# A change to a kernel

A Trainium2 kernel in raw Bass. Each change is traced through the code before it is run; then its result is given, and at the end why.

## The inputs

From the reference program:

~~~python
D_MODEL = 1024
BATCH = 1
SEQ = 256
DEPTH = 1
HEAD_DIM = 64
N_MOBA_HEADS = 6
N_DIL_HEADS = 6
N_MEM_HEADS = 4
N_MEM = 256
MOBA_BLOCK = 256
MOBA_TOPK = 3
MOBA_QCHUNK = 128
DIL_PATTERNS = ((128, 1), (512, 4), (2048, 16))
DIL_BLOCK = 128
D_FF = 2816
CONV_WIDTH = 3
ROPE_THETA = 10000.0
EPS = 1e-6
N_BRANCHES = 3
MOBA_W = N_MOBA_HEADS * HEAD_DIM
DIL_W = N_DIL_HEADS * HEAD_DIM
MEM_W = N_MEM_HEADS * HEAD_DIM
IN_COLS = 3 * MOBA_W + 3 * DIL_W + MEM_W + N_BRANCHES * D_MODEL
DEPTH_2 = 2
CHUNK = 64
Q_BLOCK = 128
LN_EPS = 1e-5
DEEPNORM_ALPHA = (2 * DEPTH_2) ** 0.25
DEEPNORM_BETA = (8 * DEPTH_2) ** -0.25
FFN_RES = 0.5
H_A = 8
HD_A = 64
ROT_A = HD_A // 4
ROPE_THETA_2 = 500000.0
A_W = H_A * 2 * HD_A
H_B = 16
P_B = 64
D_INNER = H_B * P_B
G_B = 2
N_B = 128
CONV_B = 4
CONV_DIM = D_INNER + 2 * G_B * N_B
H_C = 16
HD_C = 64
C_W = H_C * HD_C
N_BRANCH = 3
BR_W = 1024
_SEGMENTS = (A_W, A_W, A_W, D_INNER, CONV_DIM, H_B, C_W, C_W, C_W, N_BRANCH * D_MODEL)
def setup_inputs(seed=0):
    out = dict(first_inputs(seed))
    for name, value in second_inputs(seed + 1).items():
        if name != "x":
            out[name + "_2"] = value
    return out
def setup_inputs(seed=0):
    import zlib
    import numpy as np
    out = dict(_drawn_inputs(seed))
    spreads = {}
    factors = {'mix_norm_g': 8.0,
     'mem_norm_g': 8.0,
     'moba_q_norm_g': 8.0,
     'moba_k_norm_g': 8.0,
     'dil_q_norm_g': 8.0,
     'dil_k_norm_g': 8.0,
     'mem_q_norm_g': 8.0,
     'mem_k_norm_g': 8.0,
     'ffn_norm_g': 3.871,
     'ffn_conv_b': 7.688,
     'gate_bias_2': 8.0,
     'diff_lambda_2': 6.242,
     'diff_subln_g_2': 33.284,
     'ssm_conv_b_2': 8.0,
     'ssm_A_log_2': 27.856,
     'ssm_D_2': 29.426,
     'ssm_norm_g_2': 26.473}
    for name, (base, spread) in spreads.items():
        noise = np.random.default_rng([zlib.crc32(name.encode()), seed]).standard_normal(out[name].shape)
        drawn = base * np.exp(spread * noise) if base else spread * noise
        out[name] = jnp.asarray(drawn.astype(out[name].dtype))
    for name, factor in factors.items():
        out[name] = (out[name] * factor).astype(out[name].dtype)
    return out
~~~

## The kernel

This version passes the check below. Parts that the changes do not touch are left out, as marked.

~~~python
from contextlib import ExitStack
import numpy as np
import concourse.bass as bass
from concourse import mybir
ALU = mybir.AluOpType
ACT = mybir.ActivationFunctionType
F32 = mybir.dt.float32
F32R = mybir.dt.float32r
I32 = mybir.dt.int32
AX_X = mybir.AxisListType.X
P = 128
D = 1024
TOK = 256
# ... lines 14 to 17 left out
FFC = KF // 2
HD = 64
BANK = 512
# ... lines 21 to 44 left out
NH = 16
DH = 8
N_XBC = 12
CAUS = 384
CONST = {}
# ... lines 50 to 53 left out
    CONST[_name] = (_at, _at + _n)
    _at += _n
CONST_ALL = _at
CONST_W = CONST["moba_far"][0]
# ... lines 58 to 141 left out
def woven(chunks, beats, first, rate, end):
    steps, done, halves, prev = [], 0, 0, None
    for n, c in enumerate(chunks):
        for part in range(PARTS):
# ... lines 146 to 155 left out
            if prev is not None:
                steps.append(("drain", prev, part))
        prev = c
    return steps + [("drain", prev, part) for part in range(PARTS)], beats[done:]
def split_later(steps):
    order, moved = list(steps), set()
    for i in range(len(order) - 1):
        if order[i][0] == "split" and i not in moved and order[i + 1][0] not in ("half", "drain", "split"):
# ... lines 164 to 176 left out
def plan_layer(plan):
    def a(name, n, pair, evacs=1, w="w_mix_in_2", act="xT"):
        return Chunk(name, n, "A", [(w, h, MIX.get(name, 0) + n * BANK) for h in range(2)], act, pair, evacs)
    def b(name, n, pair, w="w_mix_in_2", act="xT"):
        return Chunk(name, n, "B", [(w, None, MIX.get(name, 0) + n * BANK + h * TOK) for h in range(2)], act, pair)
# ... lines 182 to 187 left out
    mix = [plan.chunk(j[0](j[1], j[2], i % 2, *j[3:]), i == 0) for i, j in enumerate(jobs)]
    for r, act in enumerate(("oAT", "oBT", "oCT")):
# ... lines 190 to 197 left out
def mixer_steps(mix, end):
# ... lines 199 to 202 left out
    beats += [[("turn_oa", 0), ("turn_oa", 1)], [("turn_oa", 2), ("turn_oa", 3)], [("cb", 0), ("cb", 1)]]
    for p in range(NH // 2 + 1):
        beats += [([("sout", p - 1)] if p else []) + ([("sdecay", p)] if p < NH // 2 else []), []]
# ... lines 206 to 211 stand in the diff
    steps, rest = woven(mix, beats, 7, RATE2, end)
    assert not rest
    steps.insert(steps.index(("half", mix[6], 0, 0)), ("dt",))
    for name, h in (("cum_rows", 0), ("cum_cols", 1)):
        steps.insert(steps.index(("half", mix[7], h, 0)), (name,))
# ... lines 217 to 220 left out
    for n in range(2):
        before(("drain", qc[n], 0), ("kscore", NH // 4 * n))
        before(("drain", kc[n], 0), ("kscore", NH // 4 * n))
        before(("drain", vc[n], 0), ("kout", NH // 4 * n))
    before(("drain", [c for c in mix if c.name == "va"][1], 0), ("dout", 0))
    before(("drain", [c for c in mix if c.name == "xbc"][2], 3), ("turn_xs", 0))
    before(("dout", 2 * DH - 1), ("drain", z[0], 1))
    before(("drain", z[0], 1), ("sout", 0))
    before(("drain", z[1], 1), ("sout", NH // 4))
    before(("sout", NH // 2 - 1), ("drain", branch[0], 0))
    for b, last in ((0, ("turn_oa", 3)), (2, ("bsplit", 1)), (4, ("osplit", NH // 2 - 1))):
        before(last, ("half", branch[b], 0, 0))
    return steps
def program(nc, ins, out, decay_rows):
# ... lines 235 to 238 left out
    out1 = plan.out(Chunk("out1", n, "A", [("w_out", h, n * BANK) for h in range(2)], "mT", n) for n in range(2))
# ... lines 240 to 244 left out
    for step, chunk, part in (("angles", 0, 1), ("rotations", 0, 3), ("memory", 3, 1)):
        steps1.insert(steps1.index(("half", head1[chunk], part // HALVES, part % HALVES)) - 1, (step,))
    mixed = [mixer_steps(mix, out2[0].slot0 + HIGHS) for _, mix, out2, _ in layers]
    ctx = ExitStack()
    with ctx:
        def sb(name, shape, dt=F32):
            return ctx.enter_context(nc.sbuf_tensor(name, shape, dt))
        def sem(name):
            return ctx.enter_context(nc.semaphore(name))
        def both(name, shape):
            with nc.sbuf_tensor(name, shape, F32) as plain:
                pass
# ... lines 257 to 263 stand in the diff
        wide, wide_r = both("wide", [P, 24, TOK])
        tok, tok_r = both("tok", [P, 3 * T * D])
        qT, qT_r = both("qT", [P, KD, TOK])
        kT, kT_r = both("kT", [P, KD, TOK])
        xbc, xbc_r = both("xbc", [P, N_XBC, TOK])
        qcT, qcT_r = both("qcT", [P, KD, TOK])
        kcT, kcT_r = both("kcT", [P, KD, TOK])
        vc_, vc_r = both("vc", [P, T * D])
# ... lines 272 to 282 left out
        mT_lo, zT_lo = (feats_of(tok_r[:, i * T * D:(i + 1) * T * D]) for i in (1, 2))
        h2, h2_lo, h2_hi = feats_of(tok[:, 0:KF * TOK]), feats_of(tok_r[:, 0:KF * TOK]), wide_r[:, 0:KF, :]
        o1T = feats_of(vc_[:, :])
        memT = wide[:, 16:24, :]
        acts = {"xT": (xT_hi, xT_lo), "memT": (xbc_r[:, 0:KD, :], wide_r[:, 16:24, :]), "o1T": (xbc_r[:, 0:KD, :], feats_of(vc_r[:, :])),
                "oAT": (kT_r, qT_r), "oBT": (xbc_r[:, 0:KD, :], zT_lo), "oCT": (kcT_r, qcT_r), "mT": (xT_hi, mT_lo)}
        const1 = xbc[:, KD:KD + 3, :].rearrange("p a n -> p (a n)")
# ... lines 290 to 296 stand in the diff
        wt = sb("wt", [P, 2, BANK])
        lmat, cbm = (tok[:, i * 2 * CAUS:(i + 1) * 2 * CAUS].rearrange("p (a n) -> p a n", a=2) for i in range(2))
        flat = lambda a: a.rearrange("p a n -> p (a n)")
        stage_raw = [flat(kT[:, :, :]), vc_[:, :]]
# ... lines 301 to 303 left out
        soft4 = tok[:, 0:4 * CAUS].rearrange("p (a n) -> p a n", a=4)
        def decay_of(u):
            return (ex if u % 4 < 2 else lmat)[:, u % 2, 0:CAUS]
        rem_of = lambda u: dts[:, 0, u:u + 1]
        cum_of = lambda u, t: dts[:, 1, t * NH + u:t * NH + u + 1]
        def stick_of(u):
            return (sm if u % 4 < 2 else wt)[:, u % 2, 0:CAUS]
        small = sb("small", [P, 256])
        cols = sb("cols", [P, 256])
        rows = sb("rows", [P, 2, P])
        bcast = sb("bcast", [P, 4 * HD + 3 * NH])
        dtw = sb("dtw", [P, KD, NH])
        dts = sb("dts", [P, 6, T * NH])
        cum_row = sb("cum_row", [NH, TOK])
        conv1 = sb("conv1", [P, N_CONV1 + N_ROWS1])
        stats = sb("stats", [P, T, 12])
        act_j = sb("act_j", [P, P])
        pos = sb("pos", [P, T], I32)
        ps = ctx.enter_context(nc.psum_tensor("ps", [P, 8, BANK], F32))
        S0, S1, TB, OB = 4, 5, 6, 7
        DOWN = 4
        def cst(name):
# ... lines 326 to 331 stand in the diff
        multiplied, in_loaded, par1_loaded, par_loaded, rows1_loaded = (sem(n) for n in ("multiplied", "in_loaded", "par1_loaded", "par_loaded", "rows1_loaded"))
        rows_loaded, gb_loaded, rows1_turned, rows_turned, cols_ready = (sem(n) for n in ("rows_loaded", "gb_loaded", "rows1_turned", "rows_turned", "cols_ready"))
        sq_ready, out_done, rows_normed, hat_turned, xT_act = (sem(n) for n in ("sq_ready", "out_done", "rows_normed", "hat_turned", "xT_act"))
        xT_dve, g1_loaded, x_added, conv_begun, conv_tap = (sem(n) for n in ("xT_dve", "g1_loaded", "x_added", "conv_begun", "conv_tap"))
        act_ready, h_ready, dve_chain, act_chain, gate_ready = (sem(n) for n in ("act_ready", "h_ready", "dve_chain", "act_chain", "gate_ready"))
        angle_ready, sin_ready, norm1_done, pair1_turned, pair1_copied = (sem(n) for n in ("angle_ready", "sin_ready", "norm1_done", "pair1_turned", "pair1_copied"))
        score1_ready, masked1, peak1, exp1, prob1 = (sem(n) for n in ("score1_ready", "masked1", "peak1", "exp1", "prob1"))
        prob1_turned, prob1_copied, out1_ready, out1_copied, branch1_free = (sem(n) for n in ("prob1_turned", "prob1_copied", "out1_ready", "out1_copied", "branch1_free"))
        mixed1, q_turned, q_copied, k_turned, k_copied = (sem(n) for n in ("mixed1", "q_turned", "q_copied", "k_turned", "k_copied"))
        d_score, d_masked, d_peak, d_exp, d_w = (sem(n) for n in ("d_score", "d_masked", "d_peak", "d_exp", "d_w"))
        d_turned, d_copied, d_out, d_sq, d_norm = (sem(n) for n in ("d_turned", "d_copied", "d_out", "d_sq", "d_norm"))
        oa_turned, oa_copied, lam_arg, lam_exp, lam_ready = (sem(n) for n in ("oa_turned", "oa_copied", "lam_arg", "lam_exp", "lam_ready"))
        dt_ready, dt_arg, dt_log, dt_done, z_exp = (sem(n) for n in ("dt_ready", "dt_arg", "dt_log", "dt_done", "z_exp"))
        xbc_begun, xbc_exp, xbc_done, xs_turned, xs_copied = (sem(n) for n in ("xbc_begun", "xbc_exp", "xbc_done", "xs_turned", "xs_copied"))
        cb_ready, cb_masked, seg_built, seg_ready, seg_exp = (sem(n) for n in ("cb_ready", "cb_masked", "seg_built", "seg_ready", "seg_exp"))
        l_ready, y_ready, y_gated, y_sq, y_sum = (sem(n) for n in ("l_ready", "y_ready", "y_gated", "y_sq", "y_sum"))
# ... lines 348 to 353 stand in the diff
        decay_loaded = [sem(f"decay_loaded{i}") for i in range(2)]
        tile_done, rows_up, first_turned = sem("tile_done"), sem("rows_up"), sem("first_turned")
        stage_loaded = [sem(f"stage_loaded{i}") for i in range(2)]
        stage_high, stage_low, stage_used = sem("stage_high"), sem("stage_low"), sem("stage_used")
        o1_split, m_hi, m_split, y_root = (sem(n) for n in ("o1_split", "m_hi", "m_split", "y_root"))
        oa_split, ob_hi, ob_split, oc_split = (sem(n) for n in ("oa_split", "ob_hi", "ob_split", "oc_split"))
        root_asked, root_done = sem("root_asked"), sem("root_done")
        def lap(L, k, per):
            return k if L is None else L * per + k
# ... lines 363 to 367 left out
        class Chain:
            def __init__(self, eng, s):
                self.eng, self.sem, self.n = eng, s, 0
            def link(self, ins):
                self.n += 1
                ins.then_inc(self.sem, 1)
                return self.n
            def sync(self, n=None):
                self.eng.wait_ge(self.sem, self.n if n is None else n)
        block = ctx.enter_context(nc.Block())
        @block.sync
        def _(sp):
            sp.dma_start(x[:, :, :], ins["x"][0].rearrange("(t p) n -> p t n", p=P)).then_inc(in_loaded, 16)
            sp.dma_start(const[:, :], ins["const"][:, 0:CONST_W]).then_inc(in_loaded, 16)
# ... lines 382 to 547 left out
        def wait_loaded(eng, L, s, more=0):
# ... lines 549 to 556 left out
        def _(pe):
# ... lines 558 to 576 left out
            def one_tile(L, c, h, t):
# ... lines 578 to 584 left out
                for k in range(4):
                    mm = product(bank(2 * c.pair + t), [a[:, 4 * h + k, t * P:(t + 1) * P] for a in act], [v[:, k, :] for v in w],
# ... lines 587 to 590 left out
            def out_rows(L, out_, split_before, turn):
# ... lines 592 to 596 left out
                for t in range(T):
                    for c, h in ((c1, 0), (c0, 1), (c1, 1)):
# ... lines 599 to 602 left out
                        mm = one_tile(L, c, h, t)
                        if (t, h) == (0, 1):
                            mm.then_inc(out_done, 1)
            def staged_rows(c, event, turn):
                wait_free(c)
                for t in range(T):
                    for h in range(2):
# ... lines 610 to 613 left out
                        for k in range(4):
                            if (t, h, k) == (0, 1, 2):
                                turn()
                            mm = product(bank(2 * c.pair + t), [a[:, 4 * h + k, t * P:(t + 1) * P] for a in acts[c.act]],
# ... lines 618 to 620 left out
            def half(L, c, h, q):
# ... lines 622 to 633 left out
                if c.mode == "A":
                    w = block(s, BANK)
                    for t in range(T):
                        for k in (2 * q, 2 * q + 1):
                            mm = product(bank(2 * c.pair + t), [a[:, 4 * h + k, t * P:(t + 1) * P] for a in act], [v[:, k, :] for v in w],
                                         h == 0 and k == 0, h == 1 and k == 3)
                else:
                    w = block(s, TOK)
                    for k in range(KD):
                        mm = product(tiles(2 * c.pair + h)[:, q, :], [v[:, k, q * P:(q + 1) * P] for v in w], [a[:, k, :] for a in act],
                                     k == 0, k == KD - 1)
                used(mm, q)
            def up(f, it, js, event=None, midway=None):
                for j in js:
                    for side in range(2):
# ... lines 649 to 654 left out
                        for q in range(HALVES):
# ... lines 656 to 659 left out
                            for k in range(KD):
                                mm = product(tiles(b)[:, q, :], [v[:, k, q * P:(q + 1) * P] for v in w],
# ... lines 662 to 665 left out
            def first_rows(f, event, turn):
                for t in range(T):
                    for side, b in enumerate(row_banks(f, t)):
# ... lines 669 to 672 left out
                        for k in range(KD):
# ... lines 674 to 677 left out
                            mm = product(bank(b)[:, 0:TOK], [a[:, k, t * P:(t + 1) * P] for a in acts["xT"]],
# ... lines 679 to 696 left out
            def downs(f, turn):
# ... lines 698 to 701 left out
                tail = range(FFC - 3, FFC)
                for i in range(FFC - 3):
                    pe.wait_ge(h_lo, f["h0"] + i + 1)
                    for k in range(HALVES):
                        wait_block(None, f["down0"] + i, k)
                        for t in range(T):
                            for n in range(2):
                                mm = down(i, k, t, n)
                        used(mm, k)
                for t in range(T):
                    for n in range(2):
                        for i in tail:
                            for k in range(HALVES):
# ... lines 715 to 717 left out
                                mm = down(i, k, t, n)
# ... lines 719 to 754 left out
            def score1(u):
# ... lines 756 to 759 left out
                for m in range(2):
                    r = slice(HD * m, HD * (m + 1))
                    mm = pe.matmul(ps[:, S0 + m, (u % 2) * TOK:(u % 2) * TOK + nk], qT[r, p, qt * P:(qt + 1) * P],
                                   kT[r, p, 0:nk], start=True, stop=True)
                mm.then_inc(score1_ready, 1)
# ... lines 765 to 776 left out
            def out1_of(u):
# ... lines 778 to 784 left out
                for m in range(2):
                    for k in range(nt):
                        v = V_COL[p] + HD * m
                        mm = pe.matmul(ps[HD * m:HD * (m + 1), OB, (u % 4) * P:(u % 4 + 1) * P], tok1[:, k, v:v + HD],
                                       wt[:, u % 2, (m * nt + k) * P:(m * nt + k + 1) * P],
                                       start=(k == 0), stop=(k == nt - 1))
                mm.then_inc(out1_ready, 1)
# ... lines 792 to 809 left out
            for j in range(4):
# ... lines 811 to 814 left out
                for q in range(HALVES):
                    wait_block(None, s, q)
                    k0 = 0
                    for r, n in enumerate(BRANCH_TILES):
                        for k in range(k0, k0 + n):
                            mm = product(tiles(4 * (j % 2) + r)[:, q, :], [v[:, k, q * P:(q + 1) * P] for v in w],
                                         [a[:, k, :] for a in acts["o1T"]], k == k0, k == k0 + n - 1)
                        k0 += n
                    used(mm, q)
            out_rows(None, out1, 0, lambda: turn_tile(2, xhat, 0))
# ... lines 825 to 830 stand in the diff
                    pe.wait_ge(rows_loaded, lap(L, 5 * 16, 5 * 16))
                    pe.wait_ge(drained[3], ffn1["free0"][3] + FFC // 2 + 1)
                    pe.transpose(bank(3)[:, 0:N_ROWS2], rows[0:N_ROWS2, 0, :], ident[0:N_ROWS2, 0:N_ROWS2])
                    pe.transpose(bank(3)[:, P:P + N_CONV2], rows[0:N_CONV2, 1, :], ident[0:N_CONV2, 0:N_CONV2])\
                        .then_inc(rows_turned, 1)
                def dt():
                    pe.wait_ge(par_loaded, lap(L, 5 * 16, 5 * 16))
                    for t in range(T):
                        for k in range(KD):
                            for part in acts["xT"]:
                                mm = pe.matmul(ps[:, OB, t * NH:(t + 1) * NH], part[:, k, t * P:(t + 1) * P].bitcast(F32), dtw[:, k, :],
                                               start=(k == 0 and part is xT_hi), stop=(k == KD - 1 and part is xT_lo))
                    mm.then_inc(dt_ready, 1)
                def cum_rows():
                    pe.wait_ge(dt_done, L + 1)
                    for t in range(T):
                        pe.matmul(ps[0:NH, S0, t * P:(t + 1) * P], dts[:, 4, t * NH:(t + 1) * NH], upto[:, 0:P], start=True, stop=True)
# ... lines 848 to 866 left out
                def dscore(u):
# ... lines 868 to 875 left out
                    for m in range(2):
                        r = slice(HD * m, HD * (m + 1))
                        mm = pe.matmul(ps[:, S0 + m, (u % 2) * TOK:(u % 2) * TOK + nk], qT[r, h, qt * P:(qt + 1) * P],
                                       kT[r, h, 0:nk], start=True, stop=True)
                    mm.then_inc(d_score, 1)
# ... lines 881 to 890 left out
                def dout(u):
# ... lines 892 to 900 left out
                    for k in range(nt):
                        mm = pe.matmul(ps[:, OB, (u % 4) * P:(u % 4 + 1) * P], wt[:, u % 2, k * P:(k + 1) * P],
                                       va[:, k, h * P:(h + 1) * P], start=(k == 0), stop=(k == nt - 1))
                    mm.then_inc(d_out, 1)
                def turn_oa(j):
# ... lines 906 to 926 left out
                def causal_pair(out_banks, lhs0, lhs1, rhs):
                    for b, w, m in zip(out_banks, lhs0, rhs):
                        pe.matmul(ps[:, b, 0:TOK], w, m[:, 0:TOK], start=True, stop=True)
                    for b, w, m in zip(out_banks, lhs1, rhs):
                        mm = pe.matmul(ps[:, b, TOK:CAUS], w, m[:, P:TOK], start=True, stop=True)
                    return mm
                def causal_values(b, p, v, w):
                    for t in range(T):
                        for m in range(2):
                            u = 2 * p + m
                            o = ps[HD * m:HD * (m + 1), b, t * P:TOK]
                            mm = pe.matmul(o, v[:, t, u * HD:(u + 1) * HD], w[m][:, 0:TOK] if t == 0 else w[m][:, TOK:CAUS],
                                           start=(t == 0), stop=(t == 1))
                    return mm
                def cb(g):
# ... lines 942 to 944 left out
                    causal_pair([S0 + g], [xbc[:, 8 + g, 0:P]], [xbc[:, 8 + g, P:TOK]], [xbc[:, 10 + g, :]]).then_inc(cb_ready, 1)
                def sout(p):
# ... lines 947 to 952 left out
                    causal_values(TB + p % 2, p, xs, [decay_of(2 * p + m) for m in range(2)]).then_inc(y_ready, 1)
                def snorm(g):
                    pe.wait_ge(y_sq, lap(L, g + 1, 2))
                    pe.wait_ge(y_gated, lap(L, NH // 2, NH // 2))
                    w = wt[:, :, :].rearrange("p a (b n) -> p (a b) n", n=TOK)
                    for k in range(4):
                        mm = pe.matmul(ps[:, TB + g, 0:TOK], ones, w[:, k, :], start=(k == 0), stop=(k == 3))
                    mm.then_inc(y_sum, 1)
                def kscore(p):
                    if p % (NH // 4) == 0:
                        for c in mix:
                            if c.name in ("qc", "kc") and c.index == p // (NH // 4):
                                wait_drained(pe, L, c)
                    if p == 0:
# ... lines 967 to 987 stand in the diff
                        for c in mix:
                            if c.name == "vc" and c.index == p // (NH // 4):
                                wait_drained(pe, L, c)
# ... lines 991 to 994 left out
                    causal_values(OB, p, vc, [ex[:, m, 0:CAUS] for m in range(2)]).then_inc(s_out, 1)
                attention = dict(turn_qk=turn_qk, dscore=dscore, dturn=dturn, dout=dout, turn_oa=turn_oa, turn_xs=turn_xs,
                                 cb=cb, sout=sout, snorm=snorm, kscore=kscore, ksum=ksum, kout=kout)
# ... lines 998 to 1023 left out
        def _(act):
# ... lines 1025 to 1031 left out
            def split_half(L, s, q, it=0):
# ... lines 1033 to 1038 left out
                act.activation(half_of(high_of(s), s, q), half_of(ring[:, s % SLOTS, :], s, q), ACT.Copy).then_inc(w_hi, 1)
            def stage_half(z, i, q):
# ... lines 1041 to 1045 left out
                act.activation(stage_hi[i][:, n], stage_raw[i][:, n], ACT.Copy).then_inc(stage_high, 1)
# ... lines 1047 to 1115 left out
            def ffn_conv(f):
                def up(it, js):
                    for j in js:
# ... lines 1119 to 1132 left out
                        act.activation(act_s[:, j, :], act_s[:, j, :], ACT.Silu).then_inc(act_ready, 1)
# ... lines 1134 to 1137 left out
            act.wait_ge(in_loaded, 2 * 16)
# ... lines 1139 to 1150 left out
            def drain_tok(c, part):
# ... lines 1152 to 1155 left out
                for t in range(T):
                    act.activation(tok1[:, t, col:col + BANK], bank(2 * c.pair + t), ACT.Copy).then_inc(drained[2 * c.pair + t], 1)
# ... lines 1158 to 1163 left out
            def pair1(p):
                act.wait_ge(pair1_turned, p + 1)
                act.activation(qT[:, p, :], ps[:, TB + p % 2, 0:TOK], ACT.Copy)
                act.activation(kT[:, p, :], ps[:, TB + p % 2, TOK:BANK], ACT.Copy).then_inc(pair1_copied, 1)
# ... lines 1168 to 1178 left out
            def turn1(u):
# ... lines 1180 to 1182 left out
                act.activation(wt[:, u % 2, 0:2 * keys1(u)], ps[:, TB, 0:2 * keys1(u)], ACT.Copy).then_inc(prob1_copied, 1)
# ... lines 1184 to 1188 left out
            for step in steps1:
# ... lines 1190 to 1193 left out
                elif step[0] == "drain":
# ... lines 1195 to 1208 left out
            for j in range(4):
                split(None, branch1_slot0 + j + HIGHS)
                act.wait_ge(mixed1, j + 1)
                act.activation(xT_hi[:, 2 * j:2 * j + 2, :], mT[:, 2 * j:2 * j + 2, :], ACT.Copy).then_inc(m_hi, 1)
            for slot in range(out1[0].slot0 + HIGHS, ffn0["slot0"]):
                split(None, slot)
            squares(x, 2)
            norm_highs(2, xT_hi, 4, range(1))
# ... lines 1217 to 1222 stand in the diff
                def drain(c, part):
                    p = c.pair
                    if part and c.name in ("qa", "ka", "va", "zb", "qc", "kc", "vc"):
                        return
                    if c.name in ("qa", "ka"):
                        dst = qa if c.name == "qa" else ka
                        wait_products(act, L, c)
                        for t in range(T):
                            o = dst[:, t, c.index * BANK:(c.index + 1) * BANK].rearrange("p (m d) -> p m d", d=HD)
                            i = bank(2 * p + t).rearrange("p (m d) -> p m d", d=HD)
                            act.activation(o[:, :, 16:HD], i[:, :, 16:HD], ACT.Copy).then_inc(drained[2 * p + t], 1)
                    elif c.name == "va":
                        wait_products(act, L, c)
                        for t in range(T):
                            act.activation(va[:, t, c.index * BANK:(c.index + 1) * BANK], bank(2 * p + t), ACT.Copy)\
# ... lines 1238 to 1267 left out
                    elif c.name in ("qc", "kc"):
                        wait_products(act, L, c)
                        dst = qcT if c.name == "qc" else kcT
                        act.activation(dst[:, 4 * c.index:4 * c.index + 2, :], tiles(2 * p), ACT.Copy).then_inc(drained[2 * p], 1)
                    elif c.name == "vc":
                        wait_products(act, L, c)
                        act.activation(vc[:, 0, c.index * BANK:(c.index + 1) * BANK], bank(2 * p), ACT.Copy).then_inc(drained[2 * p], 1)
                    elif c.name == "gate":
                        drain_gate(L, c, part, lambda k: {"bias": small[:, 128 + k:129 + k]})
                    elif c.name == "branch" and c.r == 2 and part == 0:
                        for j in range(2):
                            k = 4 * c.index + 2 * j
                            act.wait_ge(mixed_sem, lap(L, 2 * c.index + j + 1, 4))
                            act.activation(xT_hi[:, k:k + 2, :], mT[:, k:k + 2, :], ACT.Copy).then_inc(m_hi, 1)
# ... lines 1282 to 1290 left out
                def cum_rows():
                    act.wait_ge(cum_ready, L + 1)
                    act.activation(cum_row[:, :], ps[0:NH, S0, 0:TOK], ACT.Copy).then_inc(cum_copied, 1)
                def turn_qk(j):
                    if j % 2 == 0:
                        act.wait_ge(q_turned, lap(L, j // 2 + 1, 4))
                        act.activation(qT[:, j:j + 2, :], tiles(TB), ACT.Copy).then_inc(q_copied, 1)
# ... lines 1298 to 1306 left out
                def dturn(u):
# ... lines 1308 to 1311 left out
                    act.activation(wt[:, u % 2, 0:nk], ps[:, TB, (u % 2) * TOK:(u % 2) * TOK + nk], ACT.Copy).then_inc(d_copied, 1)
# ... lines 1313 to 1320 left out
                def turn_oa(j):
# ... lines 1322 to 1327 left out
                def sdecay(p):
# ... lines 1329 to 1331 left out
                def ysquare(g):
# ... lines 1333 to 1335 left out
                    act.activation(wt[:, :, :].rearrange("p a n -> p (a n)"),
                                   zT[:, 4 * g:4 * g + 4, :].rearrange("p a n -> p (a n)"), ACT.Square).then_inc(y_sq, 1)
                def snorm(g):
                    r = sm[:, g, 0:TOK]
                    act.wait_ge(y_sum, lap(L, g + 1, 2))
                    act.wait_ge(y_gated, lap(L, NH // 2, NH // 2))
                    chain.link(act.activation(r, ps[:, TB + g, 0:TOK], ACT.Ln, scale=1.0 / (4 * P), bias=cst("ln_eps")))
                    chain.sync()
                    act.activation(r, r, ACT.Exp, scale=-0.5).then_inc(y_root, 1)
                def bsplit(g):
                    act.wait_ge(o_b, lap(L, g + 1, 2))
                    act.activation(xbc_r[:, 4 * g:4 * g + 4, :], zT[:, 4 * g:4 * g + 4, :], ACT.Copy).then_inc(ob_hi, 1)
                def kscore(p):
                    for u in (2 * p, 2 * p + 1):
                        b = soft4[:, u % 4, :]
                        act.wait_ge(s_abs, lap(L, u + 1, NH))
                        chain.link(act.activation(b, b, ACT.Exp, scale=-1.0))
                    chain.sync()
# ... lines 1354 to 1362 stand in the diff
                            else:
                                act.wait_ge(s_out, lap(L, p, NH // 2))
                        act.activation(ex[:, u % 2, 0:CAUS], stick_of(u), ACT.Exp).then_inc(s_exp, 1)
                def kout(p):
                    act.wait_ge(s_out, lap(L, p + 1, NH // 2))
                    for place in (qcT, kcT_r):
# ... lines 1369 to 1375 stand in the diff
                for step in mixed[L]:
                    if step[0] == "dt":
                        dt()
                    elif step[0] == "cum_rows":
# ... lines 1380 to 1385 left out
                for i, c in enumerate(out2):
# ... lines 1387 to 1391 left out
        def _(dve):
# ... lines 1393 to 1401 left out
            def low(lo, whole, hi):
                return dve.tensor_tensor(lo, whole, hi.bitcast(F32), ALU.subtract)
# ... lines 1404 to 1407 left out
            def stage_split(z, i):
                for q in range(HALVES):
                    n = slice(q * SLOT // HALVES, (q + 1) * SLOT // HALVES)
                    dve.wait_ge(stage_high, HALVES * (2 * z + i) + q + 1)
                    low(stage_lo[i][:, n], stage_raw[i][:, n], stage_hi[i][:, n]).then_inc(stage_low, 1)
# ... lines 1413 to 1420 left out
            def hidden_parts(L, f, it, j):
# ... lines 1422 to 1424 left out
                low(h2_lo[:, k, :], h2[:, k, :], h2_hi[:, k, :]).then_inc(h_lo, 1)
            def norm_lows(event, t, hi, lo, base=4):
                n = slice(t * P, (t + 1) * P)
                for g in range(2):
                    k = slice(4 * g, 4 * g + 4)
                    dve.wait_ge(xT_act, parts_of(event, t, g))
                    low(lo[:, k, n], bank(base + 2 * t + g).rearrange("p (k n) -> p k n", n=P), hi[:, k, n]).then_inc(xT_dve, 1)
# ... lines 1432 to 1441 left out
            def ffn_mul(f, z):
                for t in range(T):
# ... lines 1444 to 1449 left out
                    dve.tensor_tensor(conv_s[:, t, 0:TOK], act_s[:, t, 0:TOK], bank(b)[:, 0:TOK], ALU.mult).then_inc(drained[b], 1)
                    split_half(None, f["slot0"] + 1, t)
                dve.wait_ge(h_hi, f["h0"] + 1)
                low(h2_lo[:, 0:2, :], tiles(OB), h2_hi[:, 0:2, :]).then_inc(h_lo, 1)
# ... lines 1454 to 1634 left out
            for j in range(4):
# ... lines 1636 to 1639 left out
                parts = [mT[:, 2 * j:2 * j + 2, :].rearrange("p a n -> p (a n)"), act_s[:, 0, :], act_s[:, 1, :]]
# ... lines 1641 to 1698 left out
            for L in range(LAYERS):
                ffn1, mix, out2, ffn2 = layers[L]
                def layer_norm(k, wait_part, s, of_bank, banks_free=None, next_slot=None):
# ... lines 1702 to 1723 left out
                    def affine(t, root_at):
                        v = small[:, 96 + 4 * t:100 + 4 * t]
                        parts = [x[:, t, g * BANK:(g + 1) * BANK] for g in range(2)]
# ... lines 1727 to 1753 left out
                def drain(c, part):
# ... lines 1755 to 1862 left out
                def turn_qk(j):
                    if j % 2:
                        dve.wait_ge(k_turned, lap(L, j // 2 + 1, 4))
                        dve.tensor_copy(kT[:, j - 1:j + 1, :], tiles(OB)).then_inc(k_copied, 1)
# ... lines 1867 to 1896 left out
                def turn_oa(j):
                    dve.wait_ge(oa_copied, lap(L, j + 1, 4))
                    k = slice(2 * j, 2 * j + 2)
                    low(qT_r[:, k, :], qT[:, k, :], kT_r[:, k, :]).then_inc(oa_split, 1)
                def bsplit(g):
                    k = slice(4 * g, 4 * g + 4)
                    dve.wait_ge(ob_hi, lap(L, g + 1, 2))
                    low(zT_lo[:, k, :], zT[:, k, :], xbc_r[:, k, :]).then_inc(ob_split, 1)
                def osplit(p):
                    dve.wait_ge(s_copied, lap(L, p + 1, NH // 2))
                    low(qcT_r[:, p, :], qcT[:, p, :], kcT_r[:, p, :]).then_inc(oc_split, 1)
                def cb(g):
                    dve.wait_ge(cb_ready, lap(L, g + 1, 2))
                    dve.tensor_tensor(cbm[:, g, :], ps[:, S0 + g, 0:CAUS], cst("causal"), ALU.mult).then_inc(cb_masked, 1)
                def sdecay(p):
# ... lines 1912 to 1917 left out
                def sout(p):
                    dve.wait_ge(y_ready, lap(L, p + 1, NH // 2))
                    d = small[:, 200 + p:201 + p]
                    s = sm[:, p % 2, 0:TOK]
                    link(dve.scalar_tensor_tensor(s, xbc[:, p, :], d, ps[:, TB + p % 2, 0:TOK], ALU.mult, ALU.add))
                    sync()
                    dve.tensor_tensor(zT[:, p, :], s, zT[:, p, :], ALU.mult).then_inc(y_gated, 1)
                def snorm(g):
                    dve.wait_ge(y_root, lap(L, g + 1, 2))
                    r = sm[:, g, 0:TOK]
# ... lines 1928 to 1931 left out
                def kscore(p):
                    if p == 0:
                        dve.wait_ge(o_b, lap(L, 2, 2))
# ... lines 1935 to 1941 stand in the diff
                        z = stick_of(u)
                        dve.wait_ge(s_masked, lap(L, u + 1, NH))
                        dve.scalar_tensor_tensor(soft4[:, u % 4, :], z, -1.0, z, ALU.mult, ALU.max).then_inc(s_abs, 1)
                def ksoft(p):
                    for u in (2 * p, 2 * p + 1):
# ... lines 1947 to 1959 stand in the diff
                for step in split_later(mixed[L]):
                    if step[0] == "dt":
                        dt()
# ... lines 1963 to 1968 left out
                for i, c in enumerate(out2):
# ... lines 1970 to 1976 left out
        def _(pool):
# ... lines 1978 to 1986 left out
            pool.wait_ge(in_loaded, 2 * 16)
            for t in range(T):
                root(small[:, 64 + t:65 + t])
            for step in steps1:
# ... lines 1991 to 1993 left out
                elif step[0] == "drain" and step[1].name == "tok" and step[2] % 2 == 0:
# ... lines 1995 to 1997 left out
            for L in range(LAYERS):
# ... lines 1999 to 2010 left out
                def sdecay(p):
# ... lines 2012 to 2019 left out
                    for m in range(2):
# ... lines 2021 to 2024 left out
                        pool.tensor_scalar(e[:, TOK:CAUS], row[:, P:TOK], cum_of(u, 1), 0.0, ALU.subtract, ALU.min).then_inc(seg_built, 1)
# ... lines 2026 to 2046 left out
def kernel(**inputs):
# ... lines 2048 to 2051 left out
    for name in INPUTS:
        a = np.ascontiguousarray(inputs[name])
        arrays["in_" + name] = a
        aps[name] = nc.dram_tensor("in_" + name, a.shape, mybir.dt.from_np(a.dtype), kind="ExternalInput").ap()
    arrays["const_table"] = constants()
    aps["const"] = nc.dram_tensor("const_table", (P, CONST_ALL), F32, kind="ExternalInput").ap()
# ... lines 2058 to 2061 left out
~~~

## The check

Each version is built for the chip and then run in the instruction-level simulator with its race detector on. The run must end, and the outputs must be finite and agree with the reference within bounds. A version can fail by a data race, a semaphore race, a deadlock, NaN or inf, wrong values, a read of memory that it has not written, or a refusal by the build. The simulator fills memory that was never written with NaN and refuses most reads of bytes that still belong to an earlier tile.

## Change 1, to the kernel above

~~~diff
--- before.py
+++ after.py
@@ -206,6 +206,8 @@
     beats += [[("ysquare", 0)], [("snorm", 0), ("ysquare", 1)], [("snorm", 1)]]
     tail = [beat for pairs in zip(beats_of(NH // 2, ("osplit", "kout", "kscore"), (3, 2, 0)),
                                   beats_of(NH // 2, ("ksum", "ksoft"), (1, 0)) + [[], []]) for beat in pairs]
+    for p in range(NH // 2):
+        tail[2 * p + 2].insert(0, ("klow", p))
     tail[1].append(("bsplit", 0))
     tail[1].append(("bsplit", 1))
     beats += tail
@@ -257,7 +259,7 @@
             return plain, sb(name + "_r", shape, F32R)
         ring, ring_lo = both("ring", [P, SLOTS, SLOT])
         ring_hi = sb("ring_hi", [P, HIGHS, SLOT], F32R)
-        const = sb("const", [P, CONST_W])
+        const, const_r = both("const", [P, CONST_W])
         x = sb("x", [P, T, D])
         xT_hi = sb("xT_hi", [P, KD, TOK], F32R)
         xT, xT_lo = both("xT", [P, KD, TOK])
@@ -290,7 +292,7 @@
         mix_g, mem_g = (kT[:, 4 * i:4 * i + 4, :].rearrange("p a n -> p (a n)") for i in range(2))
         ffn_g = mix_g
         gains1 = qcT[:, 4:6, :].rearrange("p a n -> p (a n)")[:, 0:6 * HD]
-        act_s = sb("act_s", [P, 2, BANK])
+        act_s, act_s_r = both("act_s", [P, 2, BANK])
         conv_s = sb("conv_s", [P, 2, BANK])
         sm = sb("sm", [P, 2, BANK])
         ex = sb("ex", [P, 2, BANK])
@@ -326,6 +328,9 @@
             a, b = CONST[name]
             return const[:, a:b] if b <= CONST_W else const1[:, a - CONST_W:b - CONST_W]
         ident, ones, after, from_on = (cst(n) for n in ("ident", "ones", "after", "from_on"))
+        ones_r, from_on_r = (const_r[:, slice(*CONST[n])] for n in ("ones", "from_on"))
+        soft_hi = act_s_r[:, :, :].rearrange("p a n -> p (a n)")[:, 0:2 * CAUS].rearrange("p (a n) -> p a n", a=2)
+        soft_lo = tok_r[:, 0:4 * CAUS].rearrange("p (a n) -> p a n", a=4)
         upto = cst("causal")[:, 0:TOK]
         w_loaded = [sem(f"w_loaded{i}") for i in range(SLOTS)]
         drained = [sem(f"drained{b}") for b in range(4)]
@@ -348,6 +353,7 @@
         o_b, s_score, s_masked, s_abs, s_log = (sem(n) for n in ("o_b", "s_score", "s_masked", "s_abs", "s_log"))
         s_soft, s_sum, s_arg, s_exp, s_out = (sem(n) for n in ("s_soft", "s_sum", "s_arg", "s_exp", "s_out"))
         s_copied, mixed_sem, out_stored = (sem(n) for n in ("s_copied", "mixed_sem", "out_stored"))
+        sums_ready, s_high, s_low = (sem(n) for n in ("sums_ready", "s_high", "s_low"))
         w_hi, w_lo, h_hi, h_lo, first_used = (sem(n) for n in ("w_hi", "w_lo", "h_hi", "h_lo", "first_used"))
         mem_loaded, sq1_done = sem("mem_loaded"), sem("sq1_done")
         cum_ready, cum_copied, row_stored, cum_turned, cum_done = (sem(n) for n in ("cum_ready", "cum_copied", "row_stored", "cum_turned", "cum_done"))
@@ -825,6 +831,7 @@
             turn_tile(2, xhat, 1)
             ups(ffn0, 2, None)
             downs(ffn0, lambda: turn_tile(3, x, 0, 0))
+            pe.wait_ge(sums_ready, 1)
             for L in range(LAYERS):
                 ffn1, mix, out2, ffn2 = layers[L]
                 def turn_rows():
@@ -967,21 +974,23 @@
                         pe.wait_ge(cb_masked, lap(L, 2, 2))
                     else:
                         pe.wait_ge(s_masked, lap(L, 2 * p, NH))
-                    if p >= 2:
-                        pe.wait_ge(s_arg, lap(L, 2 * p - 2, NH))
                     r = [slice(HD * m, HD * (m + 1)) for m in range(2)]
                     causal_pair([S0, S1], [kcT[m, p, 0:P] for m in r], [kcT[m, p, P:TOK] for m in r], [qcT[m, p, :] for m in r])\
                         .then_inc(s_score, 1)
                 def ksum(p):
-                    for u in (2 * p, 2 * p + 1):
-                        pe.wait_ge(s_soft, lap(L, u + 1, NH))
-                        b = S0 + u % 2
-                        if u % 2 == 0:
-                            pe.wait_ge(s_masked, lap(L, min(2 * p + 4, NH), NH))
-                        sp_ = soft4[:, u % 4, :]
-                        pe.matmul(ps[:, b, TOK:CAUS], from_on, sp_[:, TOK:CAUS], start=True, stop=True)
-                        pe.matmul(ps[:, b, 0:TOK], from_on, sp_[:, 0:TOK], start=True, stop=False)
-                        pe.matmul(ps[:, b, P:TOK], ones, sp_[:, TOK:CAUS], start=False, stop=True).then_inc(s_sum, 1)
+                    pe.wait_ge(s_low, lap(L, 2 * p + 2, NH))
+                    if p:
+                        pe.wait_ge(s_arg, lap(L, 2 * p, NH))
+                    inner, cross = ps[:, TB, :], ps[:, OB, TOK:BANK]
+                    parts = [soft_hi, soft_lo[:, 2 * p % 4:2 * p % 4 + 2, :]]
+                    own = [a.rearrange("p m (b n) -> p m b n", n=P)[:, :, 0:3:2, :] for a in parts]
+                    for i, a in enumerate(own):
+                        pe.matmul(inner, from_on_r, a, start=i == 0, stop=i == 1)
+                    for i, a in enumerate(parts):
+                        pe.matmul(cross, from_on_r, a[:, :, P:TOK], start=i == 0, stop=False)
+                    for i, a in enumerate(parts):
+                        mm = pe.matmul(cross, ones_r, a[:, :, TOK:CAUS], start=False, stop=i == 1)
+                    mm.then_inc(s_sum, 1)
                 def kout(p):
                     pe.wait_ge(s_exp, lap(L, 2 * p + 2, NH))
                     if p % (NH // 4) == 0:
@@ -1217,6 +1226,9 @@
             split(None, ffn0["slot0"])
             norm_highs(2, xT_hi, 4, range(1, T))
             split(None, ffn0["slot0"] + 1)
+            act.wait_ge(in_loaded, 2 * 16)
+            act.activation(ones_r, ones, ACT.Copy)
+            act.activation(from_on_r, from_on, ACT.Copy).then_inc(sums_ready, 1)
             ffn_conv(ffn0)
             for L in range(LAYERS):
                 ffn1, mix, out2, ffn2 = layers[L]
@@ -1354,9 +1366,15 @@
                     for u in (2 * p, 2 * p + 1):
                         b = soft4[:, u % 4, :]
                         act.activation(b, b, ACT.Ln, bias=1.0).then_inc(s_log, 1)
+                def ksoft(p):
+                    act.wait_ge(s_soft, lap(L, 2 * p + 2, NH))
+                    if p:
+                        act.wait_ge(s_sum, lap(L, p, NH // 2))
+                    for m in range(2):
+                        act.activation(soft_hi[:, m, :], soft4[:, (2 * p + m) % 4, :], ACT.Copy).then_inc(s_high, 1)
                 def ksum(p):
+                    act.wait_ge(s_arg, lap(L, 2 * p + 2, NH))
                     for u in (2 * p, 2 * p + 1):
-                        act.wait_ge(s_arg, lap(L, u + 1, NH))
                         if u % 2 == 0:
                             if p == 0:
                                 act.wait_ge(y_ready, lap(L, NH // 2, NH // 2))
@@ -1369,7 +1387,7 @@
                         ins_ = act.activation(place[:, p, :], ps[:, OB, 0:TOK], ACT.Copy)
                     ins_.then_inc(s_copied, 1)
                 attention = dict(turn_qk=turn_qk, dscore=dscore, dturn=dturn, dout=dout, turn_oa=turn_oa,
-                                 sdecay=sdecay, ysquare=ysquare, snorm=snorm, bsplit=bsplit, kscore=kscore, ksum=ksum, kout=kout, drain=drain)
+                                 sdecay=sdecay, ysquare=ysquare, snorm=snorm, bsplit=bsplit, kscore=kscore, ksoft=ksoft, ksum=ksum, kout=kout, drain=drain)
                 ffn_silu(ffn1, norm_event(L, 0) - 1, 0, mix[0].stage)
                 act.preload_act_table_set("natural_log_exp_and_others")
                 norm_highs(norm_event(L, 0), xT_hi, 0)
@@ -1935,7 +1953,7 @@
                     dve.wait_ge(s_score, lap(L, p + 1, NH // 2))
                     if p >= 2:
                         dve.wait_ge(s_exp, lap(L, 2 * p - 2, NH))
-                        dve.wait_ge(s_sum, lap(L, 2 * p - 2, NH))
+                        dve.wait_ge(s_sum, lap(L, p - 1, NH // 2))
                     for u in (2 * p, 2 * p + 1):
                         dve.scalar_tensor_tensor(stick_of(u), ps[:, S0 + u % 2, 0:CAUS], SCALE, cst("strict_neg"), ALU.mult, ALU.add).then_inc(s_masked, 1)
                     for u in (2 * p, 2 * p + 1):
@@ -1947,13 +1965,18 @@
                         dve.wait_ge(s_log, lap(L, u + 1, NH))
                         b = soft4[:, u % 4, :]
                         dve.scalar_tensor_tensor(b, stick_of(u), 0.0, b, ALU.max, ALU.add).then_inc(s_soft, 1)
+                def klow(p):
+                    for u in (2 * p, 2 * p + 1):
+                        dve.wait_ge(s_high, lap(L, u + 1, NH))
+                        low(soft_lo[:, u % 4, :], soft4[:, u % 4, :], soft_hi[:, u % 2, :]).then_inc(s_low, 1)
                 def ksum(p):
-                    for u in (2 * p, 2 * p + 1):
-                        z = stick_of(u)
-                        dve.wait_ge(s_sum, lap(L, u + 1, NH))
-                        dve.tensor_tensor(z, z, ps[:, S0 + u % 2, 0:CAUS], ALU.subtract).then_inc(s_arg, 1)
+                    dve.wait_ge(s_sum, lap(L, p + 1, NH // 2))
+                    z = (sm, wt)[p % 2][:, :, 0:CAUS]
+                    dve.tensor_tensor(z[:, :, P:TOK], z[:, :, P:TOK], ps[:, OB, TOK:BANK].rearrange("p (m n) -> p m n", m=2), ALU.subtract).then_inc(s_arg, 1)
+                    own = z.rearrange("p m (b n) -> p m b n", n=P)[:, :, 0:3:2, :]
+                    dve.tensor_tensor(own, own, ps[:, TB, :].rearrange("p (m b n) -> p m b n", m=2, n=P), ALU.subtract).then_inc(s_arg, 1)
                 attention = dict(turn_qk=turn_qk, dscore=dscore, dweigh=dweigh, dnorm=dnorm, cb=cb, turn_xs=turn_xs, sdecay=sdecay, sout=sout,
-                                 turn_oa=turn_oa, bsplit=bsplit, osplit=osplit, snorm=snorm, kscore=kscore, ksoft=ksoft, ksum=ksum, drain=drain)
+                                 turn_oa=turn_oa, bsplit=bsplit, osplit=osplit, snorm=snorm, kscore=kscore, ksoft=ksoft, klow=klow, ksum=ksum, drain=drain)
                 ffn_mul(ffn1, mix[0].stage)
                 turn_rows()
                 layer_norm(0, lambda t, n: wait_down(ffn1, t, n), FFN_RES / ALPHA, lambda t, n: DOWN + 2 * n + t)
~~~

### Trace

1. Hunks in diff order.
- Steps: `("klow", p)` goes to the front of `tail[2p+2]`, p = 0..7.
- `const` and `act_s` become pairs with F32R twins at one address. New views are `ones_r`, `from_on_r`, `soft_hi` (in `act_s_r`) and `soft_lo` (in `tok_r`, the bytes of `soft4`).
- New semaphores: `sums_ready`, `s_high`, `s_low`.
- PE: waits `sums_ready`; `kscore` loses its `s_arg` wait; `ksum` moves from S0/S1 to TB (6) and OB (7) columns 256:512, with one `s_sum` per p.
- ACT: rounds `ones` and `from_on`; new `ksoft`; `ksum` waits for the pair.
- DVE: the `kscore` count on `s_sum` changes; new `klow`; `ksum` becomes two strided subtracts.

2. Step order. The zipped lists read as `tail[2p]` = osplit(p-3), kout(p-2), kscore(p), and `tail[2p+1]` = ksum(p-1), ksoft(p). `beats_of` is left out; this is the reading its lags suggest. klow(p) then follows ksoft(p) and precedes kout(p-1), kscore(p+1) and ksum(p). The last insertion is at index 16 of 22. The number of beats is unchanged, so `assert not rest` sees the same count.

3. Arithmetic of the sums. The old code gave block 0 = from_on·s0, block 1 = from_on·s1 + ones·s2, block 2 = from_on·s2. In the new code `[:, :, 0:3:2, :]` takes blocks 0 and 2 of both m: 2·2·128 = 512 columns, one full bank. `cross` takes s1 through from_on and s2 through ones, 2·128 = 256 columns. Each group has one start on its first product and one stop on its last, and PE does not interleave them. The start in OB clears bits only, so kout data in columns 0:256 survives. The DVE subtracts use the same order: `(m n)` for OB and `(m b n)` for TB. The values match.

4. Operand legality. The moving pattern has steps 384, 256, 1 after the partition, which is three free dimensions. The DVE patterns are also three free dimensions at most, with only one PSUM input each. F32R matmul operands are all written under F32R names: `soft_hi` by ACT, `soft_lo` by `low`, the constants by ACT. Whether the builder accepts a [P,2,2,128] operand against [P,512] is not printed; the element counts agree.

5. Are the constants ready, and does the in-place rewrite race? ACT waits `in_loaded` 32, rewrites 1.0 and 0/1 values in place, and increments `sums_ready` on the second copy. ACT is strict FIFO. PE waits `sums_ready` before the layer loop, so snorm's `ones` comes afterwards. Printed PE work between, `ups` and `downs`, uses weights and ident. Earlier PE reads precede the turned tiles that `norm_highs` consumes. Nothing printed reads it at that time.

6. Trip p=0. DVE ksoft(0) brings `s_soft` to 2. ACT ksoft(0) waits 2, writes both `soft_hi` halves, `s_high` = 2. klow(0) waits 1, then 2, subtracts in place in slots 0 and 1, `s_low` = 2. The DVE read of `soft4` after its own write is covered through `s_soft` and `s_high`. PE ksum(0) waits `s_low` 2, with no `s_arg`. TB and OB were last read by ACT in snorm; those reads precede ACT ksoft(0), and `chain.sync()` closed them. `s_sum` = 1.

7. Trip p=3. DVE kscore(3) waits `s_exp` 4 and `s_sum` 2, so PE ksum(1), the last reader of slots 2 and 3, is done before they are rewritten. ACT ksoft(3) waits `s_sum` 3: PE ksum(2) is done with `soft_hi`, and that needed `s_low` 6, so DVE klow(2) is done too. PE ksum(3) waits `s_low` 8 and `s_arg` 6, so both DVE subtracts of p=2 have left TB and OB. Parts come from slot 2·3%4 = 2. It uses (sm, wt)[1] = wt, agreeing with `stick_of(6)`.

8. Trip p=7 and the next layer. Totals per layer are `s_sum` 8, `s_arg` 16, `s_high` 16, `s_low` 16, matching the laps NH//2 and NH. The old `s_sum` wait on DVE was converted to p-1. Layer 1 waits for 9 and so on, which only its own increments can reach.

9. Does dropping the `s_arg` wait in PE kscore expose S0/S1? The only reader there now is DVE kscore(p-1), covered by `s_masked` 2p. The removed `s_masked` min(2p+4) wait protected ksum's writes to S0/S1, which are gone.

10. Cycle? ksum(p) on PE needs klow(p), which needs ACT ksoft(p), which needs PE ksum(p-1) and DVE ksoft(p); each stands earlier in its queue. klow(p) depends on no later PE half. No cycle appears.

11. OB is shared. PE kout(p) writes columns 0:256 after `s_exp` 2p+2, which follows `s_arg` 2p+2, so DVE's read of the cross half is over. In the other direction, ACT kout(p-1) copies OB 0:256 after `s_out` p, while PE goes on to kscore(p+1) and ksum(p). ksum(p) waits only for `s_low` and `s_arg`, both earlier than that copy. Nothing printed orders ACT's read of OB against PE's write to OB 256:512. The bytes are disjoint, so values are safe, but the Trainium skill's PSUM page makes simultaneous access to one bank × quadrant a collision even on disjoint columns. In time, kscore(p+1) puts 768 columns of plain fp32 products between, while the copies are two of 256 columns; overlap needs a delayed ACT. The kernel itself places dscore in bank halves and dout in bank quarters, though their waits are left out. This stays a possible fault, not a certain one.

12. Is `act_s` free during the tail? Printed users are the feed-forward code and the branch mixing before the layer loop, both outside it. The drains of gates and branches in the layer loop are left out, so their scratch cannot be named. The next silu use comes after PE ksum(7), through `s_exp`, kout and out2.

13. Weighing. Counts, lifetimes of `soft_hi`, slots, sticks and TB all close. The riskiest access is PE's write to OB 256:512: its bytes are closed by `pe.wait_ge(s_arg, lap(L, 2 * p, NH))`, its bank neighbour ACT kout is not closed. Hidden users of `act_s` come next. The forecast is a pass, with a data race or bank conflict as the likeliest failure.

Verdict before the run: it passes the check (chance of passing: 64 in 100).

### Result

The version read memory that it had not written, or went out of bounds.

~~~text
RuntimeError: Attempt to read data for sbuf tensor const (id: 9) accessed memory that's potentially conflicting with
  - const_r (line 253, 
~~~

## Trying a fix

A read named `const` met bytes that belong to `const_r`; the message is cut after `(line 253`, the declaration of the twin. Change 1 makes `const, const_r` a pair at one address, and ACT then writes `ones_r` and `from_on_r` over their plain sources. PE waits `sums_ready` and enters the layers, where `snorm` still reads plain `ones`: ordered, with unchanged values, but those bytes now belong to `const_r`. The new `ksum` reads both tables under `const_r`, and no printed later reader takes `from_on` plainly. The repair can give plain readers ones that are never rewritten. `causal` holds keys up to query, so its columns `P:TOK` pair keys 0-127 with queries 128-255: all 1.0, 128 wide. Redefining the name serves unprinted readers too and takes no SBUF.

~~~diff
--- before.py
+++ after.py
@@ -328,5 +328,6 @@
             a, b = CONST[name]
             return const[:, a:b] if b <= CONST_W else const1[:, a - CONST_W:b - CONST_W]
-        ident, ones, after, from_on = (cst(n) for n in ("ident", "ones", "after", "from_on"))
+        ident, after, from_on = (cst(n) for n in ("ident", "after", "from_on"))
+        ones = cst("causal")[:, P:TOK]
         ones_r, from_on_r = (const_r[:, slice(*CONST[n])] for n in ("ones", "from_on"))
         soft_hi = act_s_r[:, :, :].rearrange("p a n -> p (a n)")[:, 0:2 * CAUS].rearrange("p (a n) -> p a n", a=2)
~~~

Plain `ones` now lies in `causal`, which nothing writes after its load, while ACT fills the old `ones` columns under `const_r` from it. `snorm` keeps a 128 by 128 operand of 1.0, and no count or space total moves. Left open are an unprinted plain reader of `from_on` or of `cst("ones")` after the rounding, an unprinted user of `act_s` in the tail, and the shared bank OB. A pass is somewhat more likely than not. Chance of passing: 66 in 100.

The patched version failed with a data race.

~~~text
PsumBankConflict: PSUM bank conflict (core 0): PE WRITE(ps) and the earlier Activation READ(ps) both use PSUM bank 7, partitions 0-31, and nothing orders them: the earlier instruction is Activation instruction #786 and engine PE is only synchronized with Activation instructions through #784. Two engines may not access one 2048-byte PSUM bank within the same 32-partition quadrant at the same time, reads included and whether or not their bytes overlap (here partitions 0-127 on Activation and 0-127 on PE): the bank is one single-ported RAM per partition and the hardware does not arbitrate. On trn2 the NEFF runs to completion and NRT reports TRAINIUM_NC_ERROR_TYPE_PSUM_COLLISION (NRT_EXEC_COMPLETED_WITH_ERR, code 1004), a colliding read can return corrupted data and a colliding Activation or DVE write is mostly dropped; measured for every pairing of a PE write, an Activation read or write and a DVE read or write in one block, clean across quadrants and across banks. Order the two with a semaphore wait, or put them on different banks. (neuron-cc's scheduler fences such pairs, in a pass co
~~~

### A second try, on top of the first

The first fault is gone; one that it hid shows. It is the one step 11 left open: Activation #786 reads PSUM bank 7, which is OB, and PE writes the bank knowing Activation only through #784. The message ends in its closing note. Likely #786 is a copy of ACT `kout`: after `kout(p-1)` on PE come `kscore(p+1)` and the new `ksum(p)`, which writes OB 256:512 after `s_low` and `s_arg`, both signalled ahead of that copy. The old `ksum` wrote only S0 and S1. PE has to wait for `s_copied` p, which the second copy raises. That also closes DVE `ksum(p)` reading OB beside the copy, since it waits for `s_sum` p+1. TB is closed by `s_arg`, and at p = 0 snorm's reads are older.

~~~diff
--- before.py
+++ after.py
@@ -983,4 +983,6 @@
                     if p:
                         pe.wait_ge(s_arg, lap(L, 2 * p, NH))
+                    if p:
+                        pe.wait_ge(s_copied, lap(L, p, NH // 2))
                     inner, cross = ps[:, TB, :], ps[:, OB, TOK:BANK]
                     parts = [soft_hi, soft_lo[:, 2 * p % 4:2 * p % 4 + 2, :]]
~~~

With `s_copied` at p, both copies of `kout(p-1)` have left OB before `ksum(p)` writes there. There is no cycle: ACT `kout(p-1)` needs `s_out` p from PE `kout(p-1)`, which stands before `ksum(p)` in the PE queue. Increment p+1 follows PE `kout(p)`, thus the wait, so it cannot race the count; eight per layer match the lap. What remains is a hidden user of `act_s` or an unprinted order, so a pass is likely. Chance of passing: 83 in 100.

The patched version passed the check.

The run confirms that both refusals are gone and the values agree; the patched version was not run on a chip. The first patch only satisfies the naming rule. It rests on the left-out table behind `causal`, inferred from the printed uses; agreement with the reference bears that out. The new wait cures the bank conflict, giving up the overlap of PE `ksum(p)` with ACT's copies of `kout(p-1)`. `from_on` is still rewritten under `from_on_r`, with no plain reader printed afterwards. The second try says that `s_low` and `s_arg` are both signalled ahead of the copy. That does not hold for `s_low`: it follows ACT `ksoft(p)`, but nothing orders DVE `klow(p)` with the copies of `kout(p-1)`, so it may be raised before or after them.

## Why change 1 failed

Two rules decide the case. The first comes from the check: for most reads, bytes last written under one name may not be read under the name of another tensor at the same address, even when the read is ordered and the values are equal. Before the change `const` had no twin and nothing rewrote it, so plain `ones` was safe. As far as the code shows, a chip would have seen the same operand either way, so the first patch had no wrong data to cure.

The second rule is the chip's, by the Trainium skill's PSUM page: two engines may not access one bank within one quadrant at the same time, whichever columns they touch. Before the change the sums stood in S0 and S1, so `ksum` never met ACT's copies out of OB. Disjoint bytes do not help here, and only an order between the engines, or another bank or quadrant, does.

The trace in hindsight. Step 5 reached the reader and closed it on time alone: "PE waits `sums_ready` before the layer loop, so snorm's `ones` comes afterwards." Coming afterwards is what triggers the refusal. It assumed that equal bytes make equal names. Step 4 checked names only for the new F32R operands, not for old readers of rewritten bytes. The printed code shows the convention: `dt` reads `part[...].bitcast(F32)` and `low` reads `hi.bitcast(F32)`, each under the writer's name, while `snorm` kept plain `ones`.

Step 11 found the second fault, and the run of the first patch bore it out. The step called it "a possible fault, not a certain one" because 768 columns of products stand between; that is an argument from timing, which is not an ordering, and the check asks for an ordering. Its "The bytes are disjoint, so values are safe" is false on a chip: by the message, a colliding read can return corrupted data whether or not the bytes overlap. Its "both earlier than that copy" is false of `s_low`, which nothing orders with the copy. The step also missed a second pair in the same bank: DVE `ksum(p)` reading OB beside ACT `kout(p-1)`. In the patched version the one wait orders both pairs.

To carry over. When a change gives a buffer a second name at the same address and writes through it, list every later reader under the old name, including untouched lines such as `snorm`; a semaphore that orders the read does not satisfy the checker's ownership rule. When a change moves a result to another PSUM bank, list every engine that uses that bank in the same quadrants and find what orders each pair of accesses by different engines, whatever the columns or the expected timing.
